# A change to a kernel

A Trainium2 kernel in raw Bass. Each change is traced through the code before it is run; then its result is given, and at the end why.

## The inputs

From the reference program:

~~~python
D_MODEL = 2048
BATCH = 1
SEQ = 256
DEPTH = 1
GRID_W = 64
CTX_LEN = 256
D_MIX = D_MODEL
HEAD_DIM = 128
D_ATTN = D_MIX // 2
N_Q_HEADS = D_ATTN // HEAD_DIM
N_KV_HEADS = 2
Q_PER_KV = N_Q_HEADS // N_KV_HEADS
D_KV = N_KV_HEADS * HEAD_DIM
WINDOW = 128
BLOCK = 128
D_GMLP = D_MIX // 4
N_GMLP_HEADS = D_GMLP // HEAD_DIM
GMLP_CHUNK = 128
D_CONV = D_MIX - D_ATTN - D_GMLP
CONV_WIDTH = 31
Q_END = D_ATTN
K_END = Q_END + D_KV
V_END = K_END + D_KV
G_END = V_END + 2 * D_GMLP
D_IN = G_END + 2 * D_CONV
N_EXPERTS = 16
N_EXPERT_GROUPS = 4
EXPERTS_PER_GROUP = N_EXPERTS // N_EXPERT_GROUPS
TOP_K = 2
D_EXPERT = 1024
ROPE_THETA = 10000.0
EPS = 1e-6
NEG_INF = -1e30
kernel_name = 'hybrid_parallel_heads_dit_block'
_drawn_inputs = setup_inputs
def setup_inputs(seed: int = 0) -> dict:
    key = jax.random.key(seed)
    ks = jax.random.split(key, 26)
    f32 = jnp.float32
    D = D_MODEL
    def nrm(k, shape, s):
        return jax.random.normal(k, shape, f32) * s
    return {
        'x': nrm(ks[0], (BATCH, SEQ, D), 1.0),
        'c': nrm(ks[1], (BATCH, D), 1.0),
        'ctx': nrm(ks[2], (BATCH, CTX_LEN, D), 1.0),
        'c_ctx': nrm(ks[3], (D,), 1.0),
        'w_mod': nrm(ks[4], (DEPTH, D, 6 * D), 0.5 * D ** -0.5),
        'b_mod': nrm(ks[5], (DEPTH, 6 * D), 0.02),
        'norm_mix_g': 1.0 + nrm(ks[6], (DEPTH, D), 0.02),
        'norm_ffn_g': 1.0 + nrm(ks[7], (DEPTH, D), 0.02),
        'w_in': nrm(ks[8], (DEPTH, D, D_IN), D ** -0.5),
        'w_out': nrm(ks[9], (DEPTH, D_MIX, D), D_MIX ** -0.5),
        'q_norm_g': 1.0 + nrm(ks[10], (DEPTH, HEAD_DIM), 0.02),
        'k_norm_g': 1.0 + nrm(ks[11], (DEPTH, HEAD_DIM), 0.02),
        'attn_sink': nrm(ks[12], (DEPTH, N_Q_HEADS), 0.5),
        'gmlp_ln_g': 1.0 + nrm(ks[13], (DEPTH, D_GMLP), 0.02),
        'gmlp_ln_b': nrm(ks[14], (DEPTH, D_GMLP), 0.02),
        'gmlp_w_s': nrm(ks[15], (DEPTH, N_GMLP_HEADS, GMLP_CHUNK, GMLP_CHUNK), GMLP_CHUNK ** -0.5),
        'gmlp_b_s': 1.0 + nrm(ks[16], (DEPTH, N_GMLP_HEADS, GMLP_CHUNK), 0.02),
        'conv_w': nrm(ks[17], (DEPTH, CONV_WIDTH, D_CONV), CONV_WIDTH ** -0.5),
        'conv_b': nrm(ks[18], (DEPTH, D_CONV), 0.02),
        'conv_ln_g': 1.0 + nrm(ks[19], (DEPTH, D_CONV), 0.02),
        'conv_ln_b': nrm(ks[20], (DEPTH, D_CONV), 0.02),
        'w_router': nrm(ks[21], (D, N_EXPERTS), D ** -0.5),
        'router_bias': nrm(ks[22], (N_EXPERTS,), 0.01),
        'w_gate': nrm(ks[23], (DEPTH, N_EXPERTS, D, D_EXPERT), D ** -0.5),
        'w_up': nrm(ks[24], (DEPTH, N_EXPERTS, D, D_EXPERT), D ** -0.5),
        'w_down': nrm(ks[25], (DEPTH, N_EXPERTS, D_EXPERT, D), D_EXPERT ** -0.5),
    }
def setup_inputs(seed=0):
    import zlib
    import numpy as np
    out = dict(_drawn_inputs(seed))
    spreads = {}
    factors = {'norm_mix_g': 5.218,
     'q_norm_g': 24.207,
     'k_norm_g': 25.789,
     'attn_sink': 8.0,
     'gmlp_ln_g': 33.024,
     'gmlp_ln_b': 34.322,
     'gmlp_b_s': 32.171,
     'conv_b': 64.0,
     'conv_ln_g': 200.0,
     'conv_ln_b': 64.0,
     'norm_ffn_g': 8.0,
     'router_bias': 7.804}
    for name, (base, spread) in spreads.items():
        noise = np.random.default_rng([zlib.crc32(name.encode()), seed]).standard_normal(out[name].shape)
        drawn = base * np.exp(spread * noise) if base else spread * noise
        out[name] = __import__('jax').numpy.asarray(drawn.astype(out[name].dtype))
    for name, factor in factors.items():
        out[name] = (out[name] * factor).astype(out[name].dtype)
    return out
~~~

## The kernel

This version passes the check below. Parts that the changes do not touch are left out, as marked.

~~~python
from contextlib import ExitStack
import numpy as np
import concourse.bass as bass
from concourse import mybir
F32 = mybir.dt.float32
I32 = mybir.dt.int32
ALU = mybir.AluOpType
ACT = mybir.ActivationFunctionType
AX = mybir.AxisListType
P = 128
D = 2048
KT = D // P
SEQ = 256
TT = SEQ // P
HD = 128
# ... lines 16 to 19 left out
NE, NG, EPG = 16, 4, 4
# ... lines 21 to 23 left out
N = 512
SLOTS = 8
PRE_SLOTS = 6
HALF = D // 2
HALF_SLOTS = 4
CH = 2048
BASE, REST = 32, 64
BLK = BASE + REST
NBLK = -(-SEQ // BLK)
CAND = NBLK * NE
JOBS = NE + (2 * SEQ - NE) // BLK + 1
JCH = 24
JOB_SLOTS = 12
FIRST_EXPERT = NE - 1
GROUPS = [("a", 2560), ("g", 3072), ("q0", 0), ("kv", 1024), ("q1", 512), ("v", 2048), ("u", 1536)]
A_, G_, Q0_, KV_, Q1_, V_, U_ = range(7)
def make_schedule():
    seq = [("tok", 0), ("tok", 1)] + [("mod", 0, 0, c) for c in range(4)]
# ... lines 42 to 48 left out
    after = {
        (KV_, 1): [("qT", 0)], (Q1_, 0): [("convsum",)], (Q1_, 1): [("kT",)], (Q1_, 2): [("convsq",)], (V_, 2): [("qT", 1)],
    }
    halves = {2: 0, 5: 1}
    hpos = 0
    for g in range(KV_, 7):
        for c in range(4):
            busy = (g, c) >= (Q1_, 3) and hpos < NH
            seq += [("win", g, 4 * c + i) for i in range(3)]
# ... lines 58 to 63 stand in the diff
                hpos += 1
            if (g, c) >= (Q1_, 2) and hpos < NH:
                seq.append(("head", hpos, 0))
# ... lines 67 to 88 stand in the diff
NPRE = len(CHUNK_STEPS)
NUMBER = {s: n for n, s in enumerate(CHUNK_STEPS)}
def constants():
    p = np.arange(P)[:, None]
# ... lines 93 to 129 left out
    at, cols = {}, 0
    for k, v in t.items():
        at[k] = (cols, v.shape[1])
# ... lines 133 to 138 left out
for _name, _n in PARAM_COLS:
    PARAM_AT[_name] = (PARAMS, _n)
    PARAMS += _n
# ... lines 142 to 148 stand in the diff
        def sem(name):
            return stack.enter_context(nc.semaphore(name))
        ring = sb("ring", [P, SLOTS, CH])
# ... lines 152 to 154 left out
        tokens = big[:, 0:2 * TT * D].rearrange("p (t d) -> p t d", t=2 * TT)
        nT_all = big[:, 2 * TT * D:]
        early = sb("early", [P, 2, D])
        halves = sb("halves", [P, 2, HALF])
        modrow = sb("modrow", [P, 2, N])
        silu_c = sb("silu_c", [P, KT, 32])
        modcol = sb("modcol", [P, 5, KT, 2])
        scale_mix = sb("scale_mix", [P, KT, 2])
        scale_ffn = sb("scale_ffn", [P, KT])
# ... lines 164 to 167 left out
        rs_tok = sb("rs_tok", [P, 2 * TT])
# ... lines 169 to 173 left out
        probs = sb("probs", [P, 2, N])
        small = sb("small", [P, 64])
        n_i = sb("n_i", [1, 4 * JOBS + 1], I32)
# ... lines 177 to 182 left out
        def k_(name):
            at, n = CONST_AT[name]
            if at >= CONST_COLS:
                return heads[:, at - CONST_COLS:at - CONST_COLS + n]
            return const[:, at:at + n]
# ... lines 188 to 190 left out
        ident, ones = k_("ident"), k_("ones")
# ... lines 192 to 199 left out
        hrT = nT_all[:, TT * D:2 * TT * D].rearrange("p (k t) -> p k t", k=KT)
        def part(buf, at, n):
            return buf[:, at:at + n]
        SORTED = TT * D
# ... lines 204 to 209 stand in the diff
        outs = [part(spare2, 0, N), part(spare2, N, 2 * N).rearrange("p (h n) -> p h n", h=2)]
        hT = [part(spare2, 3 * N, 256), part(bufA, 0, 512)]
        silu_g = [part(bufA, 512, 256), part(work, 0, 512)]
# ... lines 213 to 215 left out
        rt = heads[:, 0:24 * TT * NE].rearrange("p (i t e) -> p i t e", i=24, t=TT)
# ... lines 217 to 224 left out
        gate_b = early[:, 0, :]
        gate_out = [early[:, 0, 0:N], early[:, 0, N:3 * N].rearrange("p (h n) -> p h n", h=2)]
# ... lines 227 to 237 left out
        ps = stack.enter_context(nc.psum_tensor("ps", [P, 8, N], F32))
        Z = [ps[:, i, :] for i in range(4)]
        S = [ps[:, 4, :], ps[:, 5, :]]
        C = [ps[:, 2, :], ps[:, 3, :]]
        T, M = ps[:, 6, :], ps[:, 7, :]
# ... lines 243 to 245 left out
        pair = {A_: 0, G_: 2, Q0_: 4, KV_: 0, Q1_: 4, V_: 0, U_: 4}
        par_in, const_in, tok_in, ctx_in, rest_in, misc_in = (sem(s) for s in (
            "par_in", "const_in", "tok_in", "ctx_in", "rest_in", "misc_in"))
        half_in = [sem(f"half_in{i}") for i in range(HALF_SLOTS)]
# ... lines 250 to 256 stand in the diff
        job_landed = [sem(f"job_landed{i}") for i in range(JOB_SLOTS)]
        slot_free = sem("slot_free")
        zeroed = sem("zeroed")
        silu_done = sem("silu_done")
        sumsq_done, scaled, tokT_done = sem("sumsq_done"), sem("scaled"), sem("tokT_done")
        tokT_act, tokT_dve = sem("tokT_act"), sem("tokT_dve")
        row_done, row_saved, ext_done, modcol_saved = (sem(s) for s in (
            "row_done", "row_saved", "ext_done", "modcol_saved"))
        scale_done, nT_ready, nC_ready = sem("scale_done"), sem("nT_ready"), sem("nC_ready")
        a_saved, g_saved, conv_done = (sem(s) for s in ("a_saved", "g_saved", "conv_done"))
        csum_done, centred, csq_saved, csq_done, cnorm = (sem(s) for s in (
            "csum_done", "centred", "csq_saved", "csq_done", "cnorm"))
        conv_saved = sem("conv_saved")
        sq_saved, qk_read, v_saved, rope_done, headT_done, headT_saved = (sem(s) for s in (
            "sq_saved", "qk_read", "v_saved", "rope_done", "headT_done", "headT_saved"))
        score_done, neg_max, exp_done, den_done, probs_done, pT_done, pT0_saved, pT1_saved, pv_done, pv_saved = (
            sem(s) for s in ("score_done", "neg_max", "exp_done", "den_done", "probs_done", "pT_done",
                             "pT0_saved", "pT1_saved", "pv_done", "pv_saved"))
        gelu_v, v_ready, spatial_done, mixed_saved, gelu_u, gated, gatedT_done, gatedT_saved = (
            sem(s) for s in ("gelu_v", "v_ready", "spatial_done", "mixed_saved", "gelu_u", "gated",
                             "gatedT_done", "gatedT_saved"))
        bcast_done, bcast_saved = sem("bcast_done"), sem("bcast_saved")
        h_ready, hT_done, hT_saved, hsq_done, wr_ready = (sem(s) for s in (
            "h_ready", "hT_done", "hT_saved", "hsq_done", "wr_ready"))
        logit_done, logit_saved, score_saved, rbias_row, mask_ready, pos_done, cand_ready, candT_done = (
            sem(s) for s in ("logit_done", "logit_saved", "score_saved", "rbias_row", "mask_ready",
                             "pos_done", "cand_ready", "candT_done"))
        count_saved, order_done, table_oh, table_done, table_ready = (sem(s) for s in (
            "count_saved", "order_done", "table_oh", "table_done", "table_ready"))
        oh_ready, gathered, sorted_saved, xg_ready, silu_saved, hidden_ready, shift_ready = (sem(s) for s in (
            "oh_ready", "gathered", "sorted_saved", "xg_ready", "silu_saved", "hidden_ready", "shift_ready"))
        ehT_done, ehT_saved, scattered, summed = (sem(s) for s in (
            "ehT_done", "ehT_saved", "scattered", "summed"))
# ... lines 290 to 295 stand in the diff
        def slot(n):
            return ring[:, place(n), :]
        def used_chunk(n):
            return PRE_SLOTS + n + 1
# ... lines 300 to 305 left out
        dve_count = [0]
        def link(ins):
            dve_count[0] += 1
            ins.then_inc(dve_step, 1)
            nc.vector.wait_ge(dve_step, dve_count[0])
        @block.sync
        def _(sp):
            sp.dma_start(param[:, 0:FIRST_PARAMS], params[:, 0:FIRST_PARAMS]).then_inc(par_in, 16)
# ... lines 314 to 342 left out
            jobs = sp.value_load(n_i[0:1, 4 * JOBS:4 * JOBS + 1], min_val=2, max_val=JOBS - 1)
            with sp.Fori(1, jobs) as j:
                e = sp.value_load(n_i[0:1, bass.ds(j, 1)], min_val=0, max_val=NE - 1)
                for i in range(JCH):
                    sp.wait_ge(slot_free, j * JCH + used_job(i - JOB_SLOTS))
# ... lines 348 to 350 left out
            for q in range(4):
                sp.wait_ge(out_ready, q + 1)
                t, h = q // 2, q % 2
                sp.dma_start(out[t * P:(t + 1) * P, h * 1024:(h + 1) * 1024],
                             tokens[:, t, h * 1024:(h + 1) * 1024]).then_inc(out_sent, 16)
            sp.wait_ge(out_sent, 64)
        @block.gpsimd
        def _(pool):
            pool.memset(silu_c[:], 0.0).then_inc(zeroed, 1)
# ... lines 360 to 365 stand in the diff
                pool.wait_ge(half_free, i + 1)
                pool.memset(halves[:, i % 2, :], 0.0).then_inc(half_zero, 1)
                pool.wait_ge(half_zero, i + 1)
                pool.dma_start(halves[0:1, i % 2, :], b_half[:, i * HALF:(i + 1) * HALF]).then_inc(bias_in, 16)
            def load_rows(m):
# ... lines 371 to 373 left out
                pool.dma_start(half_slots[:, m % HALF_SLOTS, :], w_half[m]).then_inc(half_in[m % HALF_SLOTS], 16)
            pool.memset(small[:, 60:61], 0.0).then_inc(half_free, 2)
            pool.memset(small[:, 59:60], 0.0).then_inc(half_step, HALF_SLOTS)
            for b in range(4):
                pool.wait_ge(scale_done, b + 1)
                for k in range(4 * b, 4 * b + 4):
                    pool.tensor_scalar(nT[:, k, SEQ:2 * SEQ], nT[:, k, SEQ:2 * SEQ], scale_mix[:, k, 1:2],
# ... lines 381 to 397 stand in the diff
            pe.wait_ge(silu_done, 1)
            for step in SCHEDULE:
                kind = step[0]
                n = NUMBER.get(step if kind != "win" else (kind, step[1], step[2] // 4 * 4))
                if n is not None:
                    pe.wait_ge(landed[place(n)], 16 * len(range(n, -1, -PRE_SLOTS)))
                if kind == "mod":
                    b, p, c4 = step[1:]
                    if c4 == 0:
                        if b:
                            pe.wait_ge(modcol_saved, 2 * b + p - 1)
# ... lines 409 to 411 left out
                    mm.then_inc(slot_free, 1)
                elif kind == "ext":
# ... lines 414 to 418 left out
                    mm.then_inc(ext_done, 1)
                elif kind == "tok":
                    t = step[1]
                    pe.wait_ge(scaled, t + 1)
                    for q in range(4):
                        if t >= 1:
                            pe.wait_ge(tokT_act if q % 2 else tokT_dve, 2 * (t - 1) + q // 2 + 1)
                        for i in range(4):
                            k = 4 * q + i
                            mm = pe.transpose(Z[q][:, i * P:(i + 1) * P], early[:, t % 2, k * P:(k + 1) * P], ident)
                        mm.then_inc(tokT_done, 1)
                elif kind == "half":
# ... lines 431 to 437 stand in the diff
                        pe.wait_ge(bcast_saved, 4)
                    if i < 2:
                        for r in range(2):
# ... lines 441 to 443 left out
                    else:
                        for q in range(8):
                            mm = pe.matmul(M[:, q:q + 1], halves[:, i % 2, q * P:(q + 1) * P], ones[:, 0:1],
                                           start=True, stop=True)
# ... lines 448 to 463 stand in the diff
                        pe.wait_ge(half_saved, 2)
                    else:
                        pe.wait_ge(bcast_saved, i)
                    pe.matmul(M, k_("spread")[:, i * P:(i + 1) * P], modrow[:, 0, :], start=True, stop=True) \
                        .then_inc(bcast_done, 1)
# ... lines 469 to 637 left out
                elif kind == "route":
# ... lines 639 to 664 left out
                    else:
# ... lines 666 to 673 left out
                        pe.matmul(Z[0][0:1, 256 + JOBS:256 + 2 * JOBS], vcol[:, 1:2], onehot_j[:],
                                  start=True, stop=True)
                        pe.matmul(Z[0][0:1, 256 + 2 * JOBS:256 + 3 * JOBS], vcol[:, 9:10], onehot_j[:],
# ... lines 677 to 733 stand in the diff
                        for kk in range(2 if 0 in parts else 0):
                            k = 2 * i + kk
                            for f in range(4):
                                mm = pe.matmul(out_b[0][BASE * f:BASE * (f + 1), :], rows[0][:, k, :],
                                               w[:, kk, f * 256:(f + 1) * 256], start=(k == 0), stop=(k == KT - 1))
                        for kk in range(2 if 1 in parts else 0):
                            k = 2 * i + kk
                            for f in range(2):
# ... lines 742 to 748 stand in the diff
                        pe.transpose(Gb[i][:, q * P:(q + 1) * P], hidden[i][:, q * P:(q + 1) * P], ident)
                for i in range(2):
                    for t in range(TT):
# ... lines 752 to 754 left out
                for i in range(8):
                    w = arrived(16 + i)
                    for q in range(4) if 0 in parts else ():
                        mm = pe.matmul(Db[0][BASE * q:BASE * (q + 1), :],
# ... lines 759 to 783 stand in the diff
        def _(act):
            copy = nc.scalar.copy
            for t in range(2 * TT):
                act.dma_start(tokens[:, t, :], (x if t < TT else ctx)[(t % TT) * P:(t % TT + 1) * P, :]) \
# ... lines 788 to 893 left out
            for i in range(4):
                act.wait_ge(bcast_done, i + 1)
                copy(gate_b[:, i * N:(i + 1) * N], M).then_inc(bcast_saved, 1)
            act.wait_ge(gatedT_done, 1)
            for t in range(TT):
                last = copy(mixT[:, 8:12, t * P:(t + 1) * P], (C[0] if t else T).rearrange("p (h t) -> p h t", h=4))
            last.then_inc(gatedT_saved, 1)
            save_half(2)
            for g in range(4):
                act.wait_ge(h_ready, g + 1)
# ... lines 904 to 909 left out
                for t in range(TT):
                    last = copy(hrT[:, 4 * g:4 * g + 4, t * P:(t + 1) * P], (T if t else C[0]).rearrange("p (k t) -> p k t", k=4))
                last.then_inc(hT_saved, 1)
                if g < 3:
# ... lines 914 to 934 stand in the diff
                last.then_inc(silu_saved, 1)
                act.wait_ge(ehT_done, j + 1)
                for i in parts:
# ... lines 938 to 957 stand in the diff
            def rsqrt(y, v, tmp):
                link(ts(y.bitcast(I32), v.bitcast(I32), 1, None, ALU.logical_shift_right))
                link(ts(y.bitcast(I32), y.bitcast(I32), -1.0, float(0x5F3759DF), ALU.mult, ALU.add))
# ... lines 961 to 965 left out
            def save_tokT(t):
                for q in (0, 2):
                    dve.wait_ge(tokT_done, 4 * t + q + 1)
                    nc.vector.tensor_copy(nT[:, 4 * q:4 * q + 4, t * P:(t + 1) * P],
                                          Z[q].rearrange("p (k t) -> p k t", k=4)).then_inc(tokT_dve, 1)
            def save_modcol(b, p):
                at = slice(4 * b, 4 * b + 4)
                dve.wait_ge(ext_done, 2 * b + p + 1)
                tt(modcol[:, p, at], (T if p else M)[:, 0:8].rearrange("p (k r) -> p k r", r=2),
                   b_mix[:, p, at].unsqueeze(2).broadcast_to([P, 4, 2]), ALU.add).then_inc(modcol_saved, 1)
# ... lines 976 to 1034 left out
            def rotate(z, at, n_heads, table, t):
# ... lines 1036 to 1040 left out
                for a, b in ((0, 64), (64, 0)):
                    last = tt(w[:, :, a:a + 64], zh[:, :, b:b + 64],
# ... lines 1043 to 1048 left out
            def rotate_q(idx, bank):
                if idx:
                    dve.wait_ge(headT_done, idx)
                for t in range(TT):
                    last = rotate(ps[:, bank + t, :], t * N, 4, 0, t)
# ... lines 1054 to 1083 left out
            for t in range(TT):
                last = tt(heads[:, N + t * SEQ:N + (t + 1) * SEQ].rearrange("p (h d) -> p h d", d=HD),
                          C[t][:, 0:SEQ].rearrange("p (h d) -> p h d", d=HD),
                          qk_gain[:, 1:2, :].broadcast_to([P, NKV, HD]), ALU.mult)
            last.then_inc(qk_read, 1)
# ... lines 1089 to 1093 left out
            sum_rows(3)
            dve.wait_ge(centred, 1)
            dve.wait_ge(csq_done, 1)
# ... lines 1097 to 1102 stand in the diff
                ts(small[:, 2:4], small[:, 0:2], -(HD ** -0.5), neg_sink[:, h:h + 1], ALU.mult, ALU.min) \
                    .then_inc(neg_max, 1)
                sum_rows(1)
# ... lines 1106 to 1108 left out
                for t in range(TT):
                    last = ts(probs[:, t, :], probs[:, t, :], small[:, 4 + t:5 + t], None, ALU.mult)
                last.then_inc(probs_done, 1)
# ... lines 1112 to 1130 left out
            for t in range(TT):
                last = tt(vbuf[:, t, :].rearrange("p (h d) -> p h d", h=4),
# ... lines 1133 to 1138 left out
            for g in range(4):
# ... lines 1140 to 1151 left out
                for t in range(TT):
                    last = tt(work[:, t * N:(t + 1) * N], ps[:, b + t, :], gate_b[:, g * N:(g + 1) * N], ALU.mult)
# ... lines 1154 to 1207 left out
            for t in range(TT):
                last = nc.vector.tensor_copy(cand[:, t, 0, :].rearrange("p (b e) -> p b e", b=NBLK),
                                             rt[:, 15, t:t + 1, :].broadcast_to([P, NBLK, NE]))
            last.then_inc(mask_ready, 1)
            for i, n in ((2, 16), (4, 17)):
                last = tt(rt[:, n], k_("e16").unsqueeze(1).broadcast_to([P, TT, NE]),
                          small[:, i:i + 2].unsqueeze(2).broadcast_to([P, TT, NE]), ALU.is_gt)
# ... lines 1215 to 1234 stand in the diff
            link(ts(vcol[:, 0:1], vcol[:, 8:9], k_("blk_ex")[0:CAND, :], None, ALU.is_gt))
            ts(vcol[:, 10:12], vcol[:, 0:2], k_("later")[0:CAND, :], None, ALU.mult).then_inc(count_saved, 1)
            link(tt(gates, scores, mask, ALU.mult))
            link(nc.vector.tensor_reduce(small[:, 0:2], gates, AX.X, ALU.add))
# ... lines 1239 to 1244 left out
            for t in range(TT):
                tt(cand[:, t, 0, :].rearrange("p (b e) -> p b e", b=NBLK),
                   rt[:, 16, t:t + 1, :].broadcast_to([P, NBLK, NE]), lows, ALU.subtract)
                last = nc.vector.tensor_copy(cand[:, t, 1, :].rearrange("p (b e) -> p b e", b=NBLK),
                                             rt[:, 14, t:t + 1, :].broadcast_to([P, NBLK, NE]))
            last.then_inc(cand_ready, 1)
# ... lines 1251 to 1266 left out
            dve.wait_ge(candT_done, 1)
            nc.vector.tensor_copy(candT.rearrange("c t i p -> c (t i p)"), C[0][0:CAND, :]).then_inc(table_oh, 1)
            dve.wait_ge(table_done, 1)
# ... lines 1270 to 1275 stand in the diff
                       job[:, 1, t, bass.ds(j, 1)], ALU.is_equal, ALU.mult)
            def add_rows(j, t, done, banks=Yb):
                for h in range(2):
# ... lines 1279 to 1294 stand in the diff
                last.then_inc(spread_saved, 1)
                if 0 in parts:
                    dve.wait_ge(slot_free, j * JCH + used_job(23))
                    tt(outs[0], Db[0], gate_out[0], ALU.mult).then_inc(outs_saved[0], 1)
                else:
                    ts(small[:, 34:35], small[:, 63:64], 1.0, None, ALU.mult).then_inc(outs_saved[0], 1)
                if 1 in parts:
                    dve.wait_ge(slot_free, j * JCH + used_job(23))
                    tt(outs[1], Db[1], gate_out[1], ALU.mult).then_inc(outs_saved[1], 1)
# ... lines 1304 to 1321 stand in the diff
    import concourse.bacc as bacc
    from concourse.bass_utils import run_bass_kernel_spmd
    a = {k: np.asarray(v) for k, v in inputs.items()}
    w_mod, w_in = a["w_mod"].reshape(D, 6 * D), a["w_in"].reshape(D, 3584)
    b_mod = a["b_mod"].reshape(6 * D)
# ... lines 1327 to 1334 left out
    small = {
# ... lines 1336 to 1347 left out
    def expert_tiles(w):
        return np.ascontiguousarray(w.reshape(NE, 8, 2, P, FE).transpose(0, 1, 3, 2, 4)).reshape(NE, 8, P, CH)
    packed = {
        "x": a["x"].reshape(SEQ, D), "ctx": a["ctx"].reshape(SEQ, D),
# ... lines 1352 to 1357 stand in the diff
        "w_in": tiles(w_in, [at for _, at in GROUPS]),
        "w_out": tiles(a["w_out"].reshape(D, D), [g * N for g in range(4)]),
        "w_gate": expert_tiles(a["w_gate"]), "w_up": expert_tiles(a["w_up"]),
# ... lines 1361 to 1364 left out
    for name, v in packed.items():
        v = np.ascontiguousarray(v, dtype=np.float32)
        arrays[name + "_dram"] = v
        args.append(nc.dram_tensor(name + "_dram", v.shape, F32, kind="ExternalInput").ap())
# ... lines 1369 to 1372 left out
~~~

## The check

Each version is built for the chip and then run in the instruction-level simulator with its race detector on. The run must end, and the outputs must be finite and agree with the reference within bounds. A version can fail by a data race, a semaphore race, a deadlock, NaN or inf, wrong values, a read of memory that it has not written, or a refusal by the build. The simulator fills memory that was never written with NaN and refuses most reads of bytes that still belong to an earlier tile.

## Change 1, to the kernel above

~~~diff
--- before.py
+++ after.py
@@ -58,6 +58,10 @@
             if busy:
                 seq.append(("head", hpos, 1))
             seq.append(("win", g, 4 * c + 3))
+            if g == KV_:
+                seq += [("gate", 3 * c + i) for i in range(3)]
+            elif g == Q1_ and c < 2:
+                seq += [("gate", 12 + 2 * c + i) for i in range(2)]
             seq += after.get((g, c), [])
             if busy:
                 seq.append(("head", hpos, 2))
@@ -67,22 +71,20 @@
                 if hpos in halves:
                     seq.append(("half", halves[hpos]))
     seq += [("spatial",), ("bcast", 0), ("bcast", 1)]
-    gate = [("gate", k) for k in range(KT)]
-    after = {(0, 0): [("bcast", 2), ("bcast", 3)], (0, 1): [("gated",)], (0, 3): [("half", 2)], (1, 3): [("half", 3)], (2, 2): [("half", 4)],
-             (3, 0): [("half", 5)] + gate[0:2], (3, 1): [("shift",), ("logits", 0)] + gate[2:4],
-             (3, 2): [("logits", 1)] + gate[4:6], (3, 3): [("shift_rows",), ("logits", 2)] + gate[6:8]}
+    after = {(0, 0): [("bcast", 2), ("bcast", 3)], (0, 1): [("gated",)], (0, 3): [("half", 2)], (1, 3): [("half", 3)],
+             (2, 2): [("half", 4)], (3, 0): [("half", 5)], (3, 1): [("shift",), ("logits", 0)],
+             (3, 2): [("logits", 1)], (3, 3): [("shift_rows",), ("logits", 2)]}
     for g in range(4):
         for c in range(4):
             seq.append(("wout", g, c))
             if g and c == 0:
                 seq.append(("hT", g - 1))
             seq += after.get((g, c), [])
-    seq += [("hT", 3)] + gate[8:9] + [("logits", 3)] + gate[9:13] + [("route", 1)] + gate[13:16]
+    seq += [("hT", 3), ("logits", 3), ("gate_b", 0), ("gate_b", 1), ("route", 1)]
     for k in range(KT):
-        seq.append(("gather", k))
-        if k in (0, 2, 5):
-            seq.append(("route", 2 + (0, 2, 5).index(k)))
-        seq += [("gate_b", (k - 8) // 2)] * (k in (8, 10))
+        seq.append(("first", k))
+        if k in (4, 8, 12):
+            seq.append(("route", 1 + k // 4))
     return seq
 SCHEDULE = make_schedule()
 CHUNK_STEPS = [s for s in SCHEDULE if s[0] in ("mod", "wout", "gate") or (s[0] == "win" and s[2] % 4 == 0)]
@@ -142,7 +144,7 @@
 FIRST_PARAMS = PARAM_AT["conv"][0]
 CONST_AT, ALL_COLS, _ = constants()
 CONST_COLS = CONST_AT["cos"][0]
-def build(nc, x, ctx, params, consts, b_half, w_mix, w_half, w_gmod, w_in, w_out, w_gate, w_up, w_down, out):
+def build(nc, x, ctx, params, consts, b_half, b_gate, w_mix, w_half, w_gmod, w_in, w_out, w_gate, w_up, w_down, out):
     with ExitStack() as stack:
         def sb(name, shape, dt=F32):
             return stack.enter_context(nc.sbuf_tensor(name, shape, dt))
@@ -204,6 +206,7 @@
         xg_all = big[:, SORTED:SORTED + KT * 2 * SEQ].rearrange("p (k s) -> p k s", k=KT)
         oh_all = work[:].rearrange("p (t s) -> p t s", t=TT)
         oh_more = bufB[:].rearrange("p (t s) -> p t s", t=TT)
+        oh_first = probs[:, :, 0:BLK]
         spare, spare2 = early[:, 1, :], halves[:].rearrange("p i n -> p (i n)")
         xg = part(spare, 0, KT * BLK).rearrange("p (k s) -> p k s", k=KT)
         spread_T = [part(spare, 1536 + 256 * i, 256).rearrange("p (t n) -> p t n", t=TT) for i in range(2)]
@@ -250,7 +253,8 @@
         bias_in, half_zero = sem("bias_in"), sem("half_zero")
         half_step, half_done, half_saved = sem("half_step"), sem("half_done"), sem("half_saved")
         shift_done = sem("shift_done")
-        gate_done, gate_saved = sem("gate_done"), sem("gate_saved")
+        gate_bias_in, gate_saved = sem("gate_bias_in"), sem("gate_saved")
+        first_ready, first_saved = sem("first_ready"), sem("first_saved")
         half_scaled = sem("half_scaled")
         half_free = sem("half_free")
         landed = [sem(f"landed{i}") for i in range(SLOTS)]
@@ -290,6 +294,7 @@
         outs_saved = [sem("outs0_saved"), sem("outs1_saved")]
         out_ready, out_sent = sem("out_ready"), sem("out_sent")
         dve_step, spread_saved = sem("dve_step"), sem("spread_saved")
+        sort_done = sem("sort_done")
         block = stack.enter_context(nc.Block())
         def place(n):
             return (n - NPRE) % PRE_SLOTS
@@ -360,6 +365,7 @@
             pool.memset(yT[:], 0.0).then_inc(zeroed, 1)
             pool.memset(small[:, 63:64], 0.0).then_inc(slot_free, PRE_SLOTS)
             pool.memset(small[:, 61:62], 0.0).then_inc(summed, 4)
+            pool.memset(small[:, 62:63], 0.0).then_inc(scattered, 4)
             pool.dma_start(heads[:, 0:ALL_COLS - CONST_COLS], consts[:, CONST_COLS:ALL_COLS]).then_inc(misc_in, 16)
             pool.dma_start(param[:, FIRST_PARAMS:PARAMS], params[:, FIRST_PARAMS:PARAMS]).then_inc(rest_in, 16)
             def start_half(i):
@@ -381,17 +387,12 @@
                                        modcol[:, 0, k, 1:2], ALU.mult, ALU.add).then_inc(nC_ready, 1)
                 for m in range(HALF_SLOTS) if b == 0 else range(HALF_SLOTS + 3 * (b - 1), HALF_SLOTS + 3 * b):
                     load_rows(m)
+            pool.wait_ge(ext_done, 8)
+            pool.dma_start(modrow[:, 1, :], b_gate[:, :]).then_inc(gate_bias_in, 16)
             for m in range(HALF_SLOTS + 9, 5 * KT):
                 load_rows(m)
             for m in range(5 * KT, 6 * KT):
                 load_rows(m)
-            for i in (6, 7):
-                start_half(i)
-            pool.wait_ge(h_ready, 4)
-            pool.memset(spare[:, 1536:2048], 0.0).then_inc(spread_saved, 1)
-            pool.wait_ge(gate_done, 1)
-            pool.memset(outs[0], 0.0).then_inc(outs_saved[0], 1)
-            pool.memset(spare2[:, N:3 * N], 0.0).then_inc(outs_saved[1], 1)
         @block.tensor
         def _(pe):
             pe.wait_ge(const_in, 16)
@@ -431,7 +432,7 @@
                     i = step[1]
                     pe.wait_ge(half_step, HALF_SLOTS + KT * (i + 1))
                     if i == 0:
-                        pe.wait_ge(modcol_saved, 8)
+                        pe.wait_ge(gate_saved, 1)
                     else:
                         pe.wait_ge(half_saved, i)
                     if i == 2:
@@ -448,16 +449,12 @@
                     mm.then_inc(half_free, 1)
                 elif kind == "gate":
                     k = step[1]
+                    if k == 0:
+                        pe.wait_ge(modcol_saved, 8)
                     for i in range(4):
-                        mm = pe.matmul(C[1][32 * i:32 * i + 32, :], silu_c[:, k, :], slot(n)[:, i * N:(i + 1) * N],
-                                       start=(k == 0), stop=False)
+                        mm = pe.matmul(M[32 * i:32 * i + 32, :], silu_c[:, k, :], slot(n)[:, i * N:(i + 1) * N],
+                                       start=(k == 0), stop=(k == KT - 1))
                     mm.then_inc(slot_free, 1)
-                    if k == KT - 1:
-                        pe.wait_ge(bias_in, 16 * 8)
-                        for i in range(4):
-                            mm = pe.matmul(C[1][32 * i:32 * i + 32, :], ones[:, 0:32],
-                                           halves[:, i // 2, (i % 2) * N:(i % 2 + 1) * N], start=False, stop=True)
-                        mm.then_inc(gate_done, 1)
                 elif kind == "bcast":
                     i = step[1]
                     if i == 0:
@@ -677,57 +674,72 @@
                                   start=True, stop=True)
                         pe.matmul(Z[0][0:1, 256 + 3 * JOBS:256 + 4 * JOBS], vcol[:, 12:13], onehot_j[:],
                                   start=True, stop=True).then_inc(table_done, 1)
-                elif kind == "gather":
+                elif kind == "first":
                     k = step[1]
                     if k == 0:
-                        pe.wait_ge(oh_ready, 1)
-                    elif k > 1:
-                        pe.wait_ge(sorted_saved, k - 1)
+                        pe.wait_ge(first_ready, 1)
+                        pe.wait_ge(bcast_saved, 6)
+                    elif k > 2:
+                        pe.wait_ge(first_saved, k - 2)
+                    bank = (S[0], S[1], M)[k % 3]
                     for t in range(TT):
-                        mm = pe.matmul(S[k % 2], tokens[:, t, k * P:(k + 1) * P], oh_all[:, t, :],
+                        mm = pe.matmul(bank[:, 0:BLK], tokens[:, t, k * P:(k + 1) * P], oh_first[:, t, :],
                                        start=(t == 0), stop=(t == TT - 1))
                     mm.then_inc(gathered, 1)
                 elif kind == "gate_b":
                     i = step[1]
                     if i == 0:
-                        pe.wait_ge(gate_saved, 1)
                         for q in range(4):
-                            mm = pe.matmul(Z[1][BASE * q:BASE * (q + 1), :], k_("spread")[:, q * P:q * P + BASE],
-                                           modrow[:, 0, :], start=True, stop=True)
+                            mm = pe.matmul(S[0][BASE * q:BASE * (q + 1), :], k_("spread")[:, q * P:q * P + BASE],
+                                           modrow[:, 1, :], start=True, stop=True)
                     else:
                         for q in range(4):
                             mm = pe.matmul(C[q % 2][REST * (q // 2):REST * (q // 2 + 1), :],
-                                           k_("spread")[:, q * P:q * P + REST], modrow[:, 0, :],
+                                           k_("spread")[:, q * P:q * P + REST], modrow[:, 1, :],
                                            start=True, stop=True)
                     mm.then_inc(bcast_done, 1)
             def scatter(j, t, banks=Yb):
                 if t == 0:
-                    pe.wait_ge(outs_saved[0], j + 1)
-                    pe.wait_ge(spread_saved, j + 1)
-                    pe.wait_ge(summed, j * 4 + 4)
+                    pe.wait_ge(outs_saved[0], j)
+                    pe.wait_ge(spread_saved, j)
+                    pe.wait_ge(summed, j * 4)
                 for q in range(4):
                     if t == 1 and q % 2 == 0 and banks is Yb:
-                        pe.wait_ge(summed, j * 4 + (5 + q // 2))
+                        pe.wait_ge(summed, j * 4 + (1 + q // 2))
                     pe.matmul(banks[:, q, :], spread_T[0][BASE * q:BASE * (q + 1), t, :],
                               outs[0][BASE * q:BASE * (q + 1), :], start=True, stop=True)
                 if t == 0:
-                    pe.wait_ge(outs_saved[1], j + 1)
+                    pe.wait_ge(outs_saved[1], j)
                 for q in (0, 2, 1, 3):
                     mm = pe.matmul(banks[:, q, :], spread_T[1][REST * (q // 2):REST * (q // 2 + 1), t, :],
                                    outs[1][REST * (q // 2):REST * (q // 2 + 1), q % 2, :], start=False, stop=True,
                                    skip_group_check=True)
                     if q % 2:
                         mm.then_inc(scattered, 1)
-            def experts(j, parts):
+            def sort_rows():
+                pe.wait_ge(oh_ready, 1)
+                for k in range(KT):
+                    if k > 1:
+                        pe.wait_ge(sorted_saved, k - 1)
+                    for t in range(TT):
+                        mm = pe.matmul(S[k % 2], tokens[:, t, k * P:(k + 1) * P], oh_all[:, t, :],
+                                       start=(t == 0), stop=(t == TT - 1))
+                    mm.then_inc(sort_done, 1)
+            def experts(j, parts, first=False):
                 def arrived(i):
                     pe.wait_ge(job_landed[i % JOB_SLOTS], j * (16 * JCH // JOB_SLOTS) + 16 * (i // JOB_SLOTS + 1))
                     return job_slots[i % JOB_SLOTS]
                 rows = [xg[:, :, REST:BLK] if 1 in parts else xg[:, :, 0:BASE], xg[:, :, 0:REST]]
-                pe.wait_ge(xg_ready, j + 1)
-                if 1 in parts:
-                    pe.wait_ge(outs_saved[0], j + 1)
+                if first:
+                    pe.wait_ge(first_saved, KT)
+                else:
+                    pe.wait_ge(xg_ready, j)
+                    if 1 in parts:
+                        pe.wait_ge(outs_saved[0], j)
                 for m, out_b in ((0, Gb), (1, Ub)):
-                    if m == 1:
+                    if m == 1 and first:
+                        sort_rows()
+                    elif m == 1:
                         scatter(j, 0)
                     for i in range(8):
                         w = arrived(8 * m + i).rearrange("p (k f) -> p k f", k=2)
@@ -742,7 +754,8 @@
                                 mm = pe.matmul(out_b[1][REST * f:REST * (f + 1), :], rows[1][:, k, :],
                                                w[:, kk, f * N:(f + 1) * N], start=(k == 0), stop=(k == KT - 1))
                         mm.then_inc(slot_free, 1)
-                scatter(j, 1)
+                if not first:
+                    scatter(j, 1)
                 pe.wait_ge(hidden_ready, j + 1)
                 for i in parts:
                     for q in range(2 * (i + 1)):
@@ -759,25 +772,29 @@
                                        hT[0][:, (i % 2) * P + BASE * (i // 2):(i % 2) * P + BASE * (i // 2 + 1)],
                                        w[:, q * N:(q + 1) * N], start=(i == 0), stop=(i == 7))
                     if i == 0 and 1 in parts:
-                        pe.wait_ge(spread_saved, j + 2)
+                        pe.wait_ge(spread_saved, j + 1)
                     for q in (0, 2, 1, 3) if 1 in parts else ():
                         mm = pe.matmul(Db[1][REST * (q // 2):REST * (q // 2 + 1), q % 2, :],
                                        hT[1][:, (i % 4) * P + REST * (i // 4):(i % 4) * P + REST * (i // 4 + 1)],
                                        w[:, q * N:(q + 1) * N], start=(i == 0), stop=(i == 7))
                     mm.then_inc(slot_free, 1)
             pe.wait_ge(table_ready, 1)
-            pe.wait_ge(bcast_saved, 6)
             jobs = pe.value_load(n_i[0:1, 4 * JOBS:4 * JOBS + 1], min_val=2, max_val=JOBS - 1)
-            with pe.Fori(0, jobs) as j:
-                wide = pe.value_load(n_i[0:1, bass.ds(j + JOBS, 1)], min_val=0, max_val=1)
-                full = pe.value_load(n_i[0:1, bass.ds(j + 3 * JOBS, 1)], min_val=0, max_val=1)
+            def any_job(j, first):
+                wide = pe.value_load(n_i[0:1, JOBS:JOBS + 1] if first else n_i[0:1, bass.ds(j + JOBS, 1)],
+                                     min_val=0, max_val=1)
+                full = pe.value_load(n_i[0:1, 3 * JOBS:3 * JOBS + 1] if first else n_i[0:1, bass.ds(j + 3 * JOBS, 1)],
+                                     min_val=0, max_val=1)
                 with pe.If(wide):
                     with pe.If(full):
-                        experts(j, (0, 1))
+                        experts(j, (0, 1), first)
                     with pe.Else():
-                        experts(j, (1,))
+                        experts(j, (1,), first)
                 with pe.Else():
-                    experts(j, (0,))
+                    experts(j, (0,), first)
+            any_job(0, True)
+            with pe.Fori(1, jobs) as j:
+                any_job(j, False)
             scatter(jobs, 0)
             scatter(jobs, 1, ps[:, 0:4, :])
         @block.scalar
@@ -914,21 +931,23 @@
                     save_half(3 + g)
             act.wait_ge(logit_saved, 1)
             act.activation(rt[:, 1], rt[:, 0], ACT.Sigmoid).then_inc(score_saved, 1)
-            act.wait_ge(gate_done, 1)
-            copy(modrow[:, 0, :], C[1]).then_inc(gate_saved, 1)
+            for i, bank in ((0, S[0]), (1, ps[:, 2:4, :])):
+                act.wait_ge(bcast_done, 5 + i)
+                copy(gate_out[i], bank).then_inc(bcast_saved, 1)
             for k in range(KT):
                 act.wait_ge(gathered, k + 1)
-                act.activation(xg_all[:, k, :], S[k % 2], ACT.Identity, bias=modcol[:, 3, k, 0:1],
-                               scale=scale_ffn[:, k:k + 1]).then_inc(sorted_saved, 1)
-                if k in (9, 11):
-                    act.wait_ge(bcast_done, 5 + (k - 9) // 2)
-                    copy(gate_out[(k - 9) // 2], ps[:, 2:4, :] if k == 11 else Z[1]).then_inc(bcast_saved, 1)
+                act.activation(xg[:, k, :], (S[0], S[1], M)[k % 3][:, 0:BLK], ACT.Identity,
+                               bias=modcol[:, 3, k, 0:1], scale=scale_ffn[:, k:k + 1]).then_inc(first_saved, 1)
             act.wait_ge(table_ready, 1)
             jobs = act.value_load(n_i[0:1, 4 * JOBS:4 * JOBS + 1], min_val=2, max_val=JOBS - 1)
             def job_rows(at):
                 span = big[:, bass.ds(at + SORTED, KT * 2 * SEQ)].rearrange("p (k s) -> p k s", k=KT)
                 return copy(xg, span[:, :, 0:BLK]).then_inc(xg_ready, 1)
-            def job_evac(j, parts, at):
+            def job_evac(j, parts, at, first):
+                for k in range(KT if first else 0):
+                    act.wait_ge(sort_done, k + 1)
+                    act.activation(xg_all[:, k, :], S[k % 2], ACT.Identity, bias=modcol[:, 3, k, 0:1],
+                                   scale=scale_ffn[:, k:k + 1]).then_inc(sorted_saved, 1)
                 act.wait_ge(slot_free, j * JCH + used_job(7))
                 for i in parts:
                     last = act.activation(silu_g[i], Gb[i], ACT.Silu)
@@ -938,20 +957,25 @@
                     last = copy(hT[i], Gb[i])
                 last.then_inc(ehT_saved, 1)
                 job_rows(at)
-            at = act.value_load(n_i[0:1, 2 * JOBS:2 * JOBS + 1], min_val=0, max_val=2 * SEQ - 1)
-            act.wait_ge(sorted_saved, KT)
-            job_rows(at)
-            with act.Fori(0, jobs) as j:
-                wide = act.value_load(n_i[0:1, bass.ds(j + JOBS, 1)], min_val=0, max_val=1)
-                full = act.value_load(n_i[0:1, bass.ds(j + 3 * JOBS, 1)], min_val=0, max_val=1)
-                at = act.value_load(n_i[0:1, bass.ds(j + 2 * JOBS + 1, 1)], min_val=0, max_val=2 * SEQ - 1)
+            def any_job(j, first):
+                wide = act.value_load(n_i[0:1, JOBS:JOBS + 1] if first else n_i[0:1, bass.ds(j + JOBS, 1)],
+                                      min_val=0, max_val=1)
+                full = act.value_load(n_i[0:1, 3 * JOBS:3 * JOBS + 1] if first else n_i[0:1, bass.ds(j + 3 * JOBS, 1)],
+                                      min_val=0, max_val=1)
+                after = 2 * JOBS + 1
+                at = act.value_load(n_i[0:1, after:after + 1] if first else n_i[0:1, bass.ds(j + after, 1)],
+                                    min_val=0, max_val=2 * SEQ - 1)
                 with act.If(wide):
                     with act.If(full):
-                        job_evac(j, (0, 1), at)
+                        job_evac(j, (0, 1), at, first)
                     with act.Else():
-                        job_evac(j, (1,), at)
+                        job_evac(j, (1,), at, first)
                 with act.Else():
-                    job_evac(j, (0,), at)
+                    job_evac(j, (0,), at, first)
+            any_job(0, True)
+            act.wait_ge(sorted_saved, KT)
+            with act.Fori(1, jobs) as j:
+                any_job(j, False)
         @block.vector
         def _(dve):
             tt, ts, stt = nc.vector.tensor_tensor, nc.vector.tensor_scalar, nc.vector.scalar_tensor_tensor
@@ -1097,6 +1121,9 @@
             link(ts(bc[:, 0, :], T[:, SEQ:N], 1.0 / N, EPS, ALU.mult, ALU.add))
             rsqrt(bc[:, 1, :], bc[:, 0, :], bc[:, 2, :])
             tt(acc, acc, bc[:, 1:2, :].broadcast_to([P, 4, SEQ]), ALU.mult).then_inc(cnorm, 1)
+            dve.wait_ge(gate_bias_in, 16)
+            dve.wait_ge(slot_free, used_chunk(NUMBER["gate", KT - 1]))
+            tt(modrow[:, 1, :], M, modrow[:, 1, :], ALU.add).then_inc(gate_saved, 1)
             for h in range(NH):
                 dve.wait_ge(score_done, h + 1)
                 link(nc.vector.tensor_reduce(small[:, 0:2], ps[:, 2:4, :], AX.X, ALU.max))
@@ -1215,20 +1242,21 @@
             link(last)
             link(tt(rt[:, 16], rt[:, 16], rt[:, 17], ALU.add))
             tt(rt[:, 18, 0, :], rt[:, 16, 0, :], rt[:, 16, 1, :], ALU.add).then_inc(shift_ready, 1)
+            first = rt[:, 15, :, FIRST_EXPERT]
+            tt(small[:, 10:12], first, rs_tok[:, 0:2], ALU.mult).then_inc(dve_step, 1)
+            dve_count[0] += 1
             dve.wait_ge(pos_done, 1)
+            link(nc.vector.tensor_copy(rt[:, 19], T[:, 0:2 * NE].rearrange("p (t e) -> p t e", t=TT)))
+            for t in range(TT):
+                last = ts(oh_first[:, t, :], k_("slots")[:, 0:BLK], rt[:, 19, t, FIRST_EXPERT:FIRST_EXPERT + 1],
+                          small[:, 10 + t:11 + t], ALU.is_equal, ALU.mult)
+            last.then_inc(first_ready, 1)
             pos = rt[:, 16]
-            link(nc.vector.tensor_copy(rt[:, 19], T[:, 0:2 * NE].rearrange("p (t e) -> p t e", t=TT)))
             link(tt(rt[:, 17], rt[:, 19], T[:, 2 * NE:3 * NE].unsqueeze(1).broadcast_to([P, TT, NE]), ALU.add))
             both = rt[:, 20:22]
             link(tt(both, rt[:, 12:14], rt[:, 17:18].broadcast_to([P, 2, TT, NE]), ALU.mult))
             place4 = small[:, 6:10].rearrange("p (i t) -> p i t", i=2)
             link(nc.vector.tensor_reduce(place4, both, AX.X, ALU.add))
-            for t in range(TT):
-                ts(oh_all[:, t, :], k_("slots"), place4[:, 0, t:t + 1], rs_tok[:, t:t + 1], ALU.is_equal, ALU.mult)
-                last = ts(oh_more[:, t, :], k_("slots"), place4[:, 1, t:t + 1], rs_tok[:, t:t + 1],
-                          ALU.is_equal, ALU.mult)
-            link(last)
-            tt(oh_all, oh_all, oh_more, ALU.add).then_inc(oh_ready, 1)
             link(nc.vector.tensor_copy(vcol[:, 8:9], T[0:CAND, 128:129]))
             link(ts(vcol[:, 1:2], vcol[:, 8:9], k_("blk_lo")[0:CAND, :], float(BASE), ALU.subtract, ALU.is_gt))
             ts(vcol[:, 12:13], vcol[:, 8:9], k_("blk_lo")[0:CAND, :], float(REST), ALU.subtract, ALU.is_gt)
@@ -1270,6 +1298,13 @@
             link(nc.vector.tensor_copy(job.rearrange("p i t j -> p (i t j)"), Z[0][:, 0:4 * JOBS]))
             nc.vector.tensor_copy(n_i[:, 0:4 * JOBS], Z[0][0:1, 256:256 + 4 * JOBS]).then_inc(table_ready, 1)
             dve.wait_ge(table_ready, 1)
+            for t in range(TT):
+                ts(oh_all[:, t, :], k_("slots"), place4[:, 0, t:t + 1], rs_tok[:, t:t + 1], ALU.is_equal, ALU.mult)
+                last = ts(oh_more[:, t, :], k_("slots"), place4[:, 1, t:t + 1], rs_tok[:, t:t + 1],
+                          ALU.is_equal, ALU.mult)
+            link(last)
+            tt(oh_all, oh_all, oh_more, ALU.add).then_inc(oh_ready, 1)
+            dve.wait_ge(oh_ready, 1)
             def spread_matrix(j, i, slots):
                 for t in range(TT):
                     ts(oh_out[i][:, t, :], k_(slots), job[:, 0, t, bass.ds(j, 1)],
@@ -1279,16 +1314,20 @@
                     dve.wait_ge(scattered, j * 4 + (2 * t + h + 1))
                     y = tokens[:, t, h * 1024:(h + 1) * 1024]
                     tt(y, banks[:, 2 * h:2 * h + 2, :].rearrange("p a n -> p (a n)"), y, ALU.add).then_inc(done, 1)
-            def hidden_product(j, parts):
+            def hidden_product(j, parts, first):
                 spread_matrix(j, 0, "slots_w" if 1 in parts else "slots_n")
                 spread_matrix(j, 1, "slots_m" if 1 in parts else "slots_0")
-                add_rows(j, 0, summed)
+                if not first:
+                    add_rows(j, 0, summed)
                 dve.wait_ge(silu_saved, j + 1)
                 dve.wait_ge(slot_free, j * JCH + used_job(15))
                 for i in parts:
                     last = tt(hidden[i], silu_g[i], Ub[i], ALU.mult)
                 last.then_inc(hidden_ready, 1)
-                add_rows(j, 1, summed)
+                if first:
+                    dve.wait_ge(bcast_saved, 6)
+                else:
+                    add_rows(j, 1, summed)
                 dve.wait_ge(ehT_done, j + 1)
                 for i in range(2):
                     last = nc.vector.tensor_copy(spread_T[i].rearrange("p t n -> p (t n)"), spreads[:, i, :])
@@ -1304,18 +1343,21 @@
                 else:
                     ts(small[:, 34:35], small[:, 63:64], 1.0, None, ALU.mult).then_inc(outs_saved[1], 1)
             jobs = dve.value_load(n_i[0:1, 4 * JOBS:4 * JOBS + 1], min_val=2, max_val=JOBS - 1)
-            dve.wait_ge(gathered, KT)
-            dve.wait_ge(bcast_saved, 6)
-            with dve.Fori(0, jobs) as j:
-                wide = dve.value_load(n_i[0:1, bass.ds(j + JOBS, 1)], min_val=0, max_val=1)
-                full = dve.value_load(n_i[0:1, bass.ds(j + 3 * JOBS, 1)], min_val=0, max_val=1)
+            def any_job(j, first):
+                wide = dve.value_load(n_i[0:1, JOBS:JOBS + 1] if first else n_i[0:1, bass.ds(j + JOBS, 1)],
+                                      min_val=0, max_val=1)
+                full = dve.value_load(n_i[0:1, 3 * JOBS:3 * JOBS + 1] if first else n_i[0:1, bass.ds(j + 3 * JOBS, 1)],
+                                      min_val=0, max_val=1)
                 with dve.If(wide):
                     with dve.If(full):
-                        hidden_product(j, (0, 1))
+                        hidden_product(j, (0, 1), first)
                     with dve.Else():
-                        hidden_product(j, (1,))
+                        hidden_product(j, (1,), first)
                 with dve.Else():
-                    hidden_product(j, (0,))
+                    hidden_product(j, (0,), first)
+            any_job(0, True)
+            with dve.Fori(1, jobs) as j:
+                any_job(j, False)
             add_rows(jobs, 0, out_ready)
             add_rows(jobs, 1, out_ready, ps[:, 0:4, :])
 def kernel(**inputs):
@@ -1352,6 +1394,7 @@
         "params": np.concatenate([small[k] for k, _ in PARAM_COLS], 1),
         "tables": np.concatenate([np.broadcast_to(v, (P, v.shape[1])) for v in tables.values()], 1),
         "b_half": b_mod[2 * D:6 * D].reshape(1, 4 * D),
+        "b_gate": np.repeat(b_mod[5 * D:6 * D].reshape(4, N), P // 4, 0),
         "w_mix": tiles(w_mod, [p * D + b * N for b in range(4) for p in range(2)]),
         "w_half": w_mod[:, 2 * D:5 * D].reshape(KT, P, 6, HALF).transpose(2, 0, 1, 3).reshape(6 * KT, P, HALF),
         "w_gmod": w_mod[:, 5 * D:6 * D].reshape(KT, P, D),
~~~

### Trace

1. The hunks in order.
- Schedule: gates move to KV_ (3 per chunk) and Q1_ c<2 (2 per chunk). `gate_b` moves ahead of `route 1`, and `gather` becomes `first`, with routes after k = 4, 8, 12.
- `build` gains `b_gate`. `oh_first` is a view of `probs`. Semaphores: `gate_done` goes; `gate_bias_in`, `first_ready`, `first_saved`, `sort_done` come.
- Pool: `scattered` gets +4. `b_gate` is loaded into `modrow[:, 1, :]`. Halves 6 and 7 and the memsets of spread, `outs[0]` and `outs[1]` go.
- PE: gates accumulate in M (bank 7). `half 0` waits for `gate_saved`. `first` uses S[0], S[1], M, and `gate_b` uses S[0] and C. The waits in `scatter` fall by one job. `sort_rows` takes the place of job 0's scatter, and job 0 is peeled.
- ACT: `gate_out` is copied early, `xg` is written directly, the sorting activations sit inside job 0, and job 0 is peeled.
- DVE: `modrow[:, 1, :]` is the sum of M and the bias, `oh_first` is built, `oh_all` moves after the table, and job 0 is peeled.
- Host: `b_gate` is packed.

2. Gate count. KV_ gives c=0: 0-2, c=1: 3-5, c=2: 6-8, c=3: 9-11. Q1_ gives c=0: 12,13 and c=1: 14,15. All 16 appear once, in order, so `start=(k == 0)` and `stop=(k == KT - 1)` bracket one group. `CHUNK_STEPS` and `NUMBER` derive from the same list, each gate still increments `slot_free` once, and NPRE does not change.

3. Is M free for the gates? Gate 0 waits `modcol_saved` 8, so the last `ext` read of M is over. The printed later writers are `half`, which waits `gate_saved` 1 at i=0, and `bcast` after it. `convsum` results are read from T. The banks of `qT` and `kT` are in left-out lines. The four column strips of M occupy different quadrants, so by the Trainium skill's PSUM page each strip's start clears only its own quadrant's bits.

4. Saving the gate. DVE waits `gate_bias_in` 16 and `slot_free` at `used_chunk(NUMBER["gate", KT - 1])` = PRE_SLOTS + n + 1, which is the count after gate 15. It then runs `tt(modrow[:, 1, :], M, modrow[:, 1, :], ALU.add)` with one PSUM input, which is legal. Could it deadlock with `half 0`? The save sits before the head loop on DVE, needing the work ahead of it there (the convolution among it), `gate_bias_in` and gate 15. `half 0` comes after the scores of head 2 on PE, so there is no cycle.

5. The bias. Pool waits `ext_done` 8 before overwriting `modrow[:, 1, :]`, so both modulation rows have been read. `b_gate` is 4 rows of 512 repeated 32 times, i.e. [128, 512]. Strip i of M is output columns i*512 on, and `spread` picks from quadrant q. The pool wait comes after `scale_done` 4, already downstream of modcol, so row loading cannot block in a cycle. The packed order `b_half`, `b_gate`, `w_mix` matches the new signature.

6. `gate_b`. It reads `modrow[:, 1, :]` after PE passed `gate_saved`. It writes S[0] and C before `route 1`. C[0] was last an `hT` target copied by ACT; `logits 3` consumes `hrT` and stands before `gate_b`. The exact waits in `hT` and `logits` are left out. ACT copies at `bcast_done` 5 and 6 after the sigmoid, and PE issued `gate_b` without needing ACT afterwards, so no cycle. `gate_out` overlays `gate_b` in `early[:, 0, :]`, whose readers are the w_out multiplications, over before `h_ready` 4, which ACT waited for.

7. `first` rotation. k=0,1,2 use S[0], S[1], M. k=3 waits `first_saved` 1 and reuses S[0]; k=8 waits 6, covering k=5 on M; k=15 waits 13, covering k=12 on S[0]. k=0 waits `bcast_saved` 6 = 4 + 2, so the S[0] copy is over. M's last half was saved by ACT's `save_half(5)`, queued before the gate copies and completed before them.

8. `first_ready`. `small[:, 10:12]` is produced with an increment of `dve_step` and `dve_count` raised; the next `link` waits the total, so it and `rt[:, 19]` are complete before the `ts`. The mask times `rs_tok` leaves zero for tokens outside expert 15. Slots 0..95 are compared with `rt[:, 19]`, the position before the expert offset is added. Whether that position and `slots` share a base rests on left-out constants; the old placement adds only the offset row, which a job start can cancel. Unfilled rows become the bias, finite, and the spread matrix decides which rows reach tokens.

9. `xg` is `spare[:, 0:1536]`, 16*96 columns. ACT now writes it before `table_ready`. No printed router line names `early[:, 1, :]`; some views are left out.

10. Counters of the loop. Job 0 has no scatter. Job 1: `outs_saved[0]` 1, `spread_saved` 1, `summed` 4 (pool's). `scatter(1, 0)` brings `scattered` from 4 to 6, `add_rows(1, 0)` waits 5 and 6, and `summed` becomes 6. `scatter(1, 1)` waits 5 and 6, then `scattered` reaches 8, `summed` 8. Job 2 waits 8. At the end with jobs = J: `summed` 4J, `outs_saved` J, `spread_saved` J, and `add_rows(jobs, 0)` waits 4J+1. All met. In job 0 with both parts, the D phase waits `spread_saved` 1, which DVE gives after `ehT_done` 1.

11. Does the +4 on `scattered` race? PE increments it only after `summed` 4, whose memset precedes on pool, and after row loads issued later on pool. PE cannot reach 5 without these.

12. `xg_ready`: job 0's closing `job_rows(at)` gives 1 and reads index 2*JOBS+1, job 1's start. `experts(1)` waits 1. Suspicion: that copy reads `xg_all`, but `act.wait_ge(sorted_saved, KT)` comes only after `any_job(0, True)`. PE's own wait guarantees only 14 activations. However, the SiLU activation queued behind them increments `silu_saved`, DVE waits it before `hidden_ready`, PE waits that before the transposes, and ACT waits `ehT_done` 1 before the copy. The ScalarE queue is strict FIFO, and the increment sits on an engine instruction, so the chain covers k = 14 and 15.

13. Sort banks. `sort_rows` writes S[0] and S[1] after `first_saved` KT, so the first-job reads are over. Its ACT readers drain before `silu_saved`. `oh_all` in `work` is overwritten by `silu_g[1]` only after `sort_done` KT. Job 0's scatter stood at this place and wrote four banks, so the G tiles, live across it, and the U tiles, written right behind it, must avoid those; the definitions of `Yb`, `Gb` and `Ub` are left out.

14. Removed `dve.wait_ge(gathered, KT)`. DVE now runs `spread_matrix` while PE may still read `oh_all`, or `oh_first` for k = 13..15. A clash needs `oh_out` to overlap `work` or those columns of `probs`; its definition is left out. The hidden product waits `silu_saved`, hence the whole sort. `tokens` is first changed in job 1, after the sort.

15. Removed memsets of `outs`. If job 0 is narrow, `scatter(1)` reads `outs[1]` = `spare2[:, N:3 * N]`, unwritten by any job. Are these bytes NaN? `spare2` is `halves`, filled by `pool.memset(halves[:, i % 2, :], 0.0)` for both rows, so finite, and the matching spread matrix (`slots_0`) yields zero. With only part 1, `outs[0]` is finite in the same way. `spread_T` is written by DVE in job 0 before any scatter.

16. Weighing. No printed fault stands. The riskiest new access is DVE's writing of `oh_out` during the sort, which only left-out layout can decide. Of the printed ones it is the job 1 copy from `xg_all`, closed by `act.wait_ge(ehT_done, j + 1)`. The counts balance from job 0 to the tail. The forecast is a pass, with a data race through a hidden overlap as the main alternative.

Verdict before the run: it passes the check (chance of passing: 73 in 100).

### Result

The version passed the check. It also gave the right result on a Trainium2 chip.

## Why change 1 passed

A near version failed with a data race:

~~~text
RaceCondition: Single-core race (core 0)
WRITE(early) without proper synchronization with prior op WRITE(early) which is Pool instruction #140, but this WRITE is only synchronized with Pool instructions through #122.
Prior Instruction I-704 :  PL Memset wait:S[h_ready]>=4 out=[dt.float32@early_set+3584:[[4096, 128], [1, 512]]] mode=Const constant=0  update:S[spread_saved]++1
Current Instruction I-5656 : DVE TensorCopy wait:S[ehT_done]>=1 out=[dt.float32@early_set+3584:[[4096, 128], [1, 256]]] in=[dt.float32@ps_set+1536:[[4096, 128], [1, 256]]] 
~~~

From that version to this one:

~~~diff
--- before.py
+++ after.py
@@ -394,8 +394,4 @@
             for m in range(5 * KT, 6 * KT):
                 load_rows(m)
-            pool.wait_ge(h_ready, 4)
-            pool.memset(spare[:, 1536:2048], 0.0).then_inc(spread_saved, 1)
-            pool.memset(outs[0], 0.0).then_inc(outs_saved[0], 1)
-            pool.memset(spare2[:, N:3 * N], 0.0).then_inc(outs_saved[1], 1)
         @block.tensor
         def _(pe):
@@ -705,6 +701,6 @@
             def scatter(j, t, banks=Yb):
                 if t == 0:
-                    pe.wait_ge(outs_saved[0], j + 1)
-                    pe.wait_ge(spread_saved, j + 1)
+                    pe.wait_ge(outs_saved[0], j)
+                    pe.wait_ge(spread_saved, j)
                     pe.wait_ge(summed, j * 4)
                 for q in range(4):
@@ -714,5 +710,5 @@
                               outs[0][BASE * q:BASE * (q + 1), :], start=True, stop=True)
                 if t == 0:
-                    pe.wait_ge(outs_saved[1], j + 1)
+                    pe.wait_ge(outs_saved[1], j)
                 for q in (0, 2, 1, 3):
                     mm = pe.matmul(banks[:, q, :], spread_T[1][REST * (q // 2):REST * (q // 2 + 1), t, :],
@@ -740,5 +736,5 @@
                     pe.wait_ge(xg_ready, j)
                     if 1 in parts:
-                        pe.wait_ge(outs_saved[0], j + 1)
+                        pe.wait_ge(outs_saved[0], j)
                 for m, out_b in ((0, Gb), (1, Ub)):
                     if m == 1 and first:
@@ -777,5 +773,5 @@
                                        w[:, q * N:(q + 1) * N], start=(i == 0), stop=(i == 7))
                     if i == 0 and 1 in parts:
-                        pe.wait_ge(spread_saved, j + 2)
+                        pe.wait_ge(spread_saved, j + 1)
                     for q in (0, 2, 1, 3) if 1 in parts else ():
                         mm = pe.matmul(Db[1][REST * (q // 2):REST * (q // 2 + 1), q % 2, :],
~~~

The riskiest place is the first write of `spread_T`, in the peeled job 0. That job has no scatter, so PE waits for nothing on `spread_saved` before it transposes the hidden rows.

The near version kept `pool.memset(spare[:, 1536:2048], 0.0).then_inc(spread_saved, 1)` behind `h_ready` 4. In job 0 its only `spread_saved` wait, `j + 2`, stood after the transposes. The message names that memset at `early` offset 3584 (2048 + 1536, 512 long) and the DVE copy of 256 columns there, released by `ehT_done` 1 alone. Nothing made DVE wait for that memset: the message has DVE ordered with Pool only through instruction #122, and the memset is #140. In the kernel before the change, `scatter(0, 0)` waited `spread_saved` 1 before PE gave `ehT_done`, which carried the order to DVE.

This version drops the memsets, so DVE is the only printed writer of `spread_T` in the job phase. Every count falls by one: `scatter` waits `outs_saved` and `spread_saved` at `j`, `experts` waits `outs_saved[0]` at `j`, and the down phase waits `j + 1`. Job 0 supplies 1 of each before job 1 scatters. The memsets of `outs` were likely exposed in the same way; the message does not name them.

The deciding rule, that a wait chain must order two writes of the same bytes across engines, comes from the message and the Trainium skill's architecture page on unsynced access.

The trace in hindsight. The forecast was right. Steps 10 and 15 decided it: the lowered waits balance, and "`spread_T` is written by DVE in job 0 before any scatter". Neither named the race that the memsets would have caused.

Step 3 is false where it gives `half` and `bcast` as the printed later writers of M: `first` also writes M, at k = 2, 5, 8, 11, 14; step 7 covers it.

Of step 11's two reasons, `summed` 4 proves too little, since the `scattered` memset follows the `summed` one; the row loads issued later on Pool do show that the memset was issued. The count closes it: PE adds only 2 before it needs `summed` 5, and DVE's wait for 5 needs Pool's 4.

Steps 3, 6, 8, 9, 13, 14 and 15 (`slots_0`) leaned on left-out lines. The pass settles those doubts for the simulator and its inputs; the chip run showed a right result.

To carry over. When a loop's first trip is peeled and loses a wait, check whether that wait also ordered another engine's initialising write before the trip's own write; if the initialisation goes, lower every count it fed and check that the first reader still finds written bytes.
